# A change to a kernel

A Trainium2 kernel in raw Bass. Each change is traced through the code before it is run; then its result is given, and at the end why.

## The inputs

From the reference program:

~~~python
D_MODEL = 1024
BATCH = 1
SEQ = 1024
DEPTH = 2
N_A_LAYERS = DEPTH // 2
N_B_LAYERS = DEPTH - N_A_LAYERS
PLE_DIM = 256
CONV_WIDTH = 31
CONV_EXPAND = 2
CONV_CH = CONV_EXPAND * D_MODEL
HEAD_DIM = 64
N_HEADS = D_MODEL // HEAD_DIM
ATTN_WIDTH = N_HEADS * HEAD_DIM
DILATION_GROUPS = ((128, 1), (512, 4), (2048, 16))
N_GROUPS = len(DILATION_GROUPS)
ROPE_THETA = 500000.0
ROPE_DIM = HEAD_DIM // 4
EPS = 1e-6
NEG_INF = -1e30
kernel_name = "yoco_conformer_dilated_hybrid"
_drawn_inputs = setup_inputs
def setup_inputs(seed: int = 0) -> dict:
    key = jax.random.key(seed)
    ks = jax.random.split(key, 20)
    f32 = jnp.float32
    def nrm(k, shape, fan_in):
        return jax.random.normal(k, shape, f32) * (fan_in ** -0.5)
    def gain(k, shape):
        return 1.0 + 0.02 * jax.random.normal(k, shape, f32)
    return {
        "x": jax.random.normal(ks[0], (BATCH, SEQ, D_MODEL), f32),
        "p": jax.random.normal(ks[1], (DEPTH, BATCH, SEQ, PLE_DIM), f32),
        "norm_g": gain(ks[2], (DEPTH, D_MODEL)),
        "w_in_a": nrm(ks[3], (N_A_LAYERS, D_MODEL, 3 * CONV_CH), D_MODEL),
        "conv_w": nrm(ks[4], (N_A_LAYERS, CONV_WIDTH, CONV_CH), CONV_WIDTH),
        "conv_b": 0.02 * jax.random.normal(ks[5], (N_A_LAYERS, CONV_CH), f32),
        "ln_g": gain(ks[6], (N_A_LAYERS, CONV_CH)),
        "ln_b": 0.02 * jax.random.normal(ks[7], (N_A_LAYERS, CONV_CH), f32),
        "w_out_a": nrm(ks[8], (N_A_LAYERS, CONV_CH, D_MODEL), CONV_CH),
        "kv_norm_g": gain(ks[9], (D_MODEL,)),
        "w_kv": nrm(ks[10], (D_MODEL, 2 * ATTN_WIDTH), D_MODEL),
        "k_norm_g": gain(ks[11], (HEAD_DIM,)),
        "w_in_b": nrm(ks[12], (N_B_LAYERS, D_MODEL, (N_GROUPS + 1) * ATTN_WIDTH), D_MODEL),
        "q_norm_g": gain(ks[13], (N_B_LAYERS, N_GROUPS, HEAD_DIM)),
        "w_out_b": nrm(ks[14], (N_B_LAYERS, ATTN_WIDTH, D_MODEL), ATTN_WIDTH),
        "ple_norm_g": gain(ks[15], (DEPTH, D_MODEL)),
        "w_ple_gate": nrm(ks[16], (DEPTH, D_MODEL, D_MODEL), D_MODEL),
        "w_ple_proj": nrm(ks[17], (DEPTH, PLE_DIM, D_MODEL), PLE_DIM),
    }
def setup_inputs(seed=0):
    import zlib
    import numpy as np
    out = dict(_drawn_inputs(seed))
    spreads = {}
    factors = {'norm_g': 6.3,
     'conv_b': 4.745,
     'ln_g': 8.0,
     'ln_b': 8.0,
     'kv_norm_g': 8.0,
     'k_norm_g': 8.0,
     'q_norm_g': 8.0,
     'ple_norm_g': 8.0}
    for name, (base, spread) in spreads.items():
        noise = np.random.default_rng([zlib.crc32(name.encode()), seed]).standard_normal(out[name].shape)
        drawn = base * np.exp(spread * noise) if base else spread * noise
        out[name] = __import__('jax').numpy.asarray(drawn.astype(out[name].dtype))
    for name, factor in factors.items():
        out[name] = (out[name] * factor).astype(out[name].dtype)
    return out
~~~

## The kernel

This version passes the check below. Parts that the changes do not touch are left out, as marked.

~~~python
from contextlib import ExitStack
import numpy as np
import concourse.bass as bass
from concourse import mybir
F32 = mybir.dt.float32
F32R = mybir.dt.float32r
BF16 = mybir.dt.bfloat16
ALU = mybir.AluOpType
ACT = mybir.ActivationFunctionType
AX = mybir.AxisListType
P = 128
D = 1024
S = 1024
CH = 2 * D
TAPS = 31
HEAD = 64
ROPE = HEAD // 4
PLE = 256
GROUPS = 3
EPS = 1e-6
HALF = 512
KT = D // P
CT = CH // P
PK = PLE // P
PAIRS = KT
# ... lines 26 to 28 left out
LEAD = 3
# ... lines 30 to 37 left out
B_QG = B_K + KT
B_OUTB = B_QG + 4 * PAIRS
B_PROJ1 = B_OUTB + KT
B_GATE1 = B_PROJ1 + 2
BLOCKS = B_GATE1 + KT
V_NORM = 0
V_PLE = V_NORM + 2 * KT
V_KV = V_PLE + 2 * KT
V_CB = V_KV + KT
V_LNG = V_CB + CT
V_LNB = V_LNG + CT
V_KG = V_LNB + CT
V_QG = V_KG + 1
V_CW = V_QG + GROUPS
VECS = V_CW + CT * TAPS
RES = 4
QB = S // HALF
SPAN = 128
STEPS = [(b, hh, r) for b in range(QB) for hh in range(2) for r in range(RES)]
# ... lines 57 to 62 stand in the diff
    z_dram = nc.dram_tensor("z_dram", (CT * P, S), F32, kind="Internal").ap()
    k_dram = nc.dram_tensor("k_dram", (KT * P, S), F32, kind="Internal").ap()
    v_dram = nc.dram_tensor("v_dram", (KT * P, S), F32, kind="Internal").ap()
    o_dram = nc.dram_tensor("o_dram", (KT * P, S), F32, kind="Internal").ap()
    h_dram = nc.dram_tensor("h_dram", (P, KT * S), F32, kind="Internal").ap()
    with ExitStack() as ctx:
        KB = 1024
        size = 207 * KB + 512
        arena = ctx.enter_context(nc.sbuf_tensor("arena", [P, size], mybir.dt.uint8))
        base = nc.lookup_mloc(arena).addr if False else ARENA_BASE(nc, size)
        def at(name, shape, dt, off):
            n = int(np.prod(shape[1:])) * (2 if dt == BF16 else 4)
            assert off % 32 == 0 and off + n <= size, name
            return nc.alloc_sbuf_tensor_at(name, shape, dt, offset=base + off)
        H_AT, U_AT, Y_AT, W_AT, T_AT = 0, 32 * KB, 96 * KB, 160 * KB, 184 * KB
        H = at("H", [P, KT, S], F32, H_AT)
        U = at("U", [P, 2 * KT, S], F32R, U_AT)
        Y = at("Y", [P, CT, S], F32, Y_AT)
        YR = at("YR", [P, CT, S], F32R, Y_AT)
# ... lines 82 to 118 left out
        obuf = at("obuf", [P, S], F32, H_AT + 28 * KB)
# ... lines 120 to 122 left out
        qbuf = at("qbuf", [P, 2, GROUPS, S], F32, U_AT + 24 * KB)
# ... lines 124 to 126 left out
        psum = ctx.enter_context(nc.psum_tensor("psum", [P, 8 * HALF], F32))
        G = [psum[:, 0:S], psum[:, S:2 * S]]
# ... lines 129 to 132 left out
        PT = psum[:, 5 * HALF:7 * HALF]
        MISC = psum[:, 7 * HALF:8 * HALF]
        def sem(name):
            return ctx.enter_context(nc.semaphore(name))
        w_raw_in = [sem(f"w_raw_in{s}") for s in range(2)]
        w_hi_done = sem("w_hi_done")
        w_hi_side = sem("w_hi_side")
        w_split = sem("w_split")
        zero_set = sem("zero_set")
        gemm_done = sem("gemm_done")
        c_vecs, c_x, c_misc, c_ones = sem("c_vecs"), sem("c_x"), sem("c_misc"), sem("c_ones")
        n_sq, n_log, n_root, n_tmp, n_hi, n_lo = (sem(s) for s in ("n_sq", "n_log", "n_root", "n_tmp", "n_hi", "n_lo"))
        stat0 = sem("stat0")
        sig_ready, glu_ready, conv_step, y_ready = (sem(s) for s in ("sig_ready", "glu_ready", "conv_step", "y_ready"))
        z_ready, z_stored, sq_ready, stat_ready = (sem(s) for s in ("z_ready", "z_stored", "sq_ready", "stat_ready"))
        sums_zero, part_first, prod_ready, part_add, sum_add, sq_add, x_back = (
            sem(s) for s in ("sums_zero", "part_first", "prod_ready", "part_add", "sum_add", "sq_add", "x_back"))
        glu_pad, mean_copied, conv_odd = sem("glu_pad"), sem("mean_copied"), sem("conv_odd")
        ln_step, ln_log, ln_root = sem("ln_step"), sem("ln_log"), sem("ln_root")
        z_back = [sem("z_back0"), sem("z_back1")]
        y_cent, y_norm, y_silu, yz_ready, yz_hi, yz_lo = (sem(s) for s in ("y_cent", "y_norm", "y_silu", "yz_ready", "yz_hi", "yz_lo"))
        h_mix, h_sq, h_stat = sem("h_mix"), sem("h_sq"), sem("h_stat")
        p_in, p_hi, p_lo, proj_done, pp_ready = (sem(s) for s in ("p_in", "p_hi", "p_lo", "proj_done", "pp_ready"))
        gate_sig, gate_mul, h_gate, g_sq, g_stat = (sem(s) for s in ("gate_sig", "gate_mul", "h_gate", "g_sq", "g_stat"))
        v_ready, h_stored, rope_in = (sem(s) for s in ("v_ready", "h_stored", "rope_in"))
        v_stored = [sem("v_stored0"), sem("v_stored1")]
        k_gain, k_sq, k_stat, k_log, k_root, k_chain, k_ready, k_stored = (
            sem(s) for s in ("k_gain", "k_sq", "k_stat", "k_log", "k_root", "k_chain", "k_ready", "k_stored"))
        q_gain, q_sq, q_stat, q_kept, q_log, q_root, q_chain, q_ready = (
            sem(s) for s in ("q_gain", "q_sq", "q_stat", "q_kept", "q_log", "q_root", "q_chain", "q_ready"))
        gate_exp, gate_raw, gate_chain, gate_ready = (
            sem(s) for s in ("gate_exp", "gate_raw", "gate_chain", "gate_ready"))
        kv_in = [sem("kv_in0"), sem("kv_in1")]
        mask_in_s = sem("mask_in_s")
        v_turned, v_tok = sem("v_turned"), sem("v_tok")
        sc_near, sc_ready, sc_max, m_chain, p_part, p_sum = (
# ... lines 169 to 175 stand in the diff
        @block.sync
        def _(sp):
            def load(n, s):
                sp.dma_start(W_raw[:, s, :], w_in[bass.ds(n * P, P), :]).then_inc(w_raw_in[s], 16)
            for s in range(2):
                load(s, s)
            with sp.Fori(1, BLOCKS // 2) as j:
                for s in range(2):
                    sp.wait_ge(w_raw_in[s], j * 16)
                    sp.wait_ge(w_split, j * 2 + (s - 1))
                    load(j * 2 + s, s)
        @block.gpsimd
        def _(pool):
            def split(n, j, s, reuse, before=0):
                pool.wait_ge(w_raw_in[s], (j + 1) * 16)
                if reuse:
                    pool.wait_ge(gemm_done, n - 1)
# ... lines 193 to 195 left out
                pool.tensor_tensor(W_lo[:, s, :], W_raw[:, s, :], W_hi[:, s, :].bitcast(F32),
                                   ALU.subtract).then_inc(w_split, 1)
# ... lines 198 to 214 left out
            def add_channel(c, first):
# ... lines 216 to 218 left out
                pool.tensor_tensor(sum_y[:, :], sum_y[:, :], Y[:, c, :], ALU.add).then_inc(sum_add, 1)
# ... lines 220 to 223 left out
            def low(c, u, d):
                s = (3 * u + 2 + d) % 2
                pool.wait_ge(w_hi_side, c * 3 + (d + 1))
                pool.tensor_tensor(W_lo[:, s, :], W_raw[:, s, :], W_hi[:, s, :].bitcast(F32),
                                   ALU.subtract).then_inc(w_split, 1)
# ... lines 229 to 242 left out
            with pool.Fori(2, CT // 2) as i:
# ... lines 244 to 248 left out
            def center(c):
                pool.tensor_tensor(Y[:, c, :], Y[:, c, :], SIG[:, :], ALU.subtract).then_inc(y_cent, 1)
            pool.wait_ge(mean_copied, 1)
            with pool.Fori(0, CT) as c:
                center(c)
            with pool.Fori((3 * CT + 2) // 2, BLOCKS // 2) as j:
# ... lines 255 to 257 left out
        def _(pe):
            def block_gemm(n, slot, acc, hi, lo, tiles, start=True, stop=True, ready=None):
                pe.wait_ge(w_split, n + 1)
                last = None
                for i, (wk, xk) in enumerate(tiles):
                    if ready is not None:
                        pe.wait_ge(ready[0], ready[1] + i + 1)
                    cols = slice(wk * P, wk * P + P)
                    parts = ((W_hi, hi), (W_hi, lo), (W_lo, hi))
                    for j, (w, x) in enumerate(parts):
                        for h in range(2):
                            half = slice(h * HALF, h * HALF + HALF)
                            last = pe.matmul(acc[:, half], w[:, slot, cols], x[:, xk, half],
                                             start=start and i == 0 and j == 0,
                                             stop=stop and i == len(tiles) - 1 and j == 2)
                return last
# ... lines 274 to 279 stand in the diff
                    last = pe.matmul(acc[:, half], lhsT, squares[:, half], start=start, stop=stop,
                                     skip_group_check=True)
                if signal is not None:
                    last.then_inc(signal, 1)
            pe.wait_ge(c_ones, 3)
            for k in range(KT):
                pe.wait_ge(n_sq, k + 1)
                add_stat(ones_d[:, :], Y[:, k, :], STAT, k == 0, k == KT - 1, stat0)
            def abz(c, par, first):
                if not first:
                    pe.wait_ge(glu_ready, c)
                block_gemm(c * 3, par, G[par], U_hi, U_lo, full,
                           ready=(n_lo, 0) if first else None).then_inc(gemm_done, 1)
                if not first:
                    pe.wait_ge(z_ready, c)
                block_gemm(c * 3 + 1, 1 - par, G[1 - par], U_hi, U_lo, full).then_inc(gemm_done, 1)
                pe.wait_ge(sig_ready, c + 1)
                block_gemm(c * 3 + 2, par, G[par], U_hi, U_lo, full).then_inc(gemm_done, 1)
            abz(0, 0, True)
            abz(1, 1, False)
            with pe.Fori(1, CT // 2) as i:
# ... lines 301 to 307 left out
            def feature_stat(count, squares, signal, start, stop, ready):
                pe.wait_ge(ready, count)
                add_stat(ones_d[:, :], squares, STAT, start, stop, signal)
            lead_acc = (G[0], G[1], E2)
            def out_a_lead():
                for k in range(CT):
                    pe.wait_ge(yz_lo, k + 1)
                    for m in range(LEAD):
# ... lines 316 to 319 left out
                        for j, (w, x) in enumerate(((W_hi, U), (W_hi, YR), (W_lo, U))):
                            for h in range(2):
                                half = slice(h * HALF, h * HALF + HALF)
                                last = pe.matmul(lead_acc[m][:, half], w[:, n % 2, cols], x[:, k, half],
                                                 start=k == 0 and j == 0, stop=k == CT - 1 and j == 2)
                        if at_ % KT == KT - 1:
                            last.then_inc(gemm_done, 1)
            def out_a(m, par):
                pe.wait_ge(h_mix, m - (LEAD - 1) if m < LEAD + 2 else m - 1)
                block_gemm(m * 2 + B_OUTA, 0, G[par], U, YR, full, stop=False).then_inc(gemm_done, 1)
                block_gemm(m * 2 + (B_OUTA + 1), 1, G[par], U, YR, [(k, k + KT) for k in range(KT)],
                           start=False).then_inc(gemm_done, 1)
# ... lines 332 to 343 left out
            def ple(layer, b_proj, b_gate, with_stat):
                done, root = layer * KT, 8 * (1 if layer == 0 else 4)
                for m in range(KT):
                    if m < 2:
                        pe.wait_ge(h_mix, done + KT)
# ... lines 349 to 352 left out
                    last = block_gemm(b_proj + m // 4, m // 4, G[m % 2], YR[:, PK:2 * PK, :],
                                      YR[:, 2 * PK:3 * PK, :], [(m % 4 * PK + k, k) for k in range(PK)])
                    last.then_inc(proj_done, 1)
                    if m % 4 == 3:
                        pe.wait_ge(proj_done, done + m + 1)
                        pe.sem_inc(gemm_done, 1)
                def gate(m, par, lead):
                    if lead:
# ... lines 361 to 363 left out
                    block_gemm(m + b_gate, par, G[par], U_hi, U_lo, full,
                               ready=(n_lo, root) if lead and par == 0 else None).then_inc(gemm_done, 1)
# ... lines 366 to 371 left out
                with pe.Fori(1, KT // 2) as i:
# ... lines 373 to 377 left out
            def value(m, par, lead):
                if lead:
# ... lines 380 to 382 left out
                block_gemm(m + B_V, par, G[par], U_hi, U_lo, full,
                           ready=(n_lo, 16) if lead and par == 0 else None).then_inc(gemm_done, 1)
            value(0, 0, True)
            value(1, 1, True)
            with pe.Fori(1, KT // 2) as i:
# ... lines 388 to 392 left out
            def key(m, par, lead):
                if lead:
# ... lines 395 to 397 left out
                block_gemm(m + B_K, par, G[par], U_hi, U_lo, full).then_inc(gemm_done, 1)
# ... lines 399 to 403 left out
            with pe.Fori(1, KT // 2) as i:
# ... lines 405 to 410 left out
            def project(pair, g, part):
                if part == 0:
                    if g:
                        pe.wait_ge(q_sq, pair * GROUPS + g)
# ... lines 415 to 417 left out
                last = block_gemm(pair * 4 + (B_QG + g), g % 2, G[0], Y_hi, Y_lo, tiles,
                                  start=part == 0, stop=part == 2)
                if part == 2:
                    last.then_inc(gemm_done, 1)
            def query_stats(pair, g):
                pe.wait_ge(q_sq, pair * GROUPS + (g + 1))
                for b in range(QB):
                    for r in range(RES):
                        col = (b * RES + r) * 8 + g
                        last = pe.matmul(MISC[:, col:col + 5:4],
                                         sqr[:, b * HALF + r:b * HALF + HALF:RES], hind[:, :],
                                         start=True, stop=True, skip_group_check=True)
                last.then_inc(q_stat, 1)
            def turn_values(pair, par, rnd):
                vt = vpair[:, par, :]
                bank = (PT[:, 0:HALF], PT[:, HALF:2 * HALF], MISC, PT[:, 0:HALF])[rnd]
                for k in range(4):
                    if rnd < 2:
                        src = vt[:, (rnd * 4 + k) * P:(rnd * 4 + k + 1) * P]
                    else:
                        src = vt[:, (rnd - 2) * HALF + k:(rnd - 2) * HALF + HALF:RES]
                    last = pe.transpose(bank[:, k * P:k * P + P], src, ident[:, :])
                last.then_inc(v_turned, 1)
            def scores(pair, par, s, seen):
# ... lines 442 to 444 left out
                q = [qbuf[rows, par, g, b * HALF + r:b * HALF + HALF:RES] for g in range(GROUPS)]
                n = FAR if b else SPAN
                k0 = b * HALF - (SPAN if b else 0)
# ... lines 448 to 455 left out
                piece(0, kt[:, k0:k0 + HALF], 0, m0, HALF)
                if seen is not None:
                    pe.wait_ge(p_part, seen + 2)
                if b:
                    piece(0, kt[:, k0 + HALF:k0 + NEAR], HALF, m0 + HALF, SPAN)
# ... lines 461 to 463 left out
                last = piece(2, far_keys, C2, RES * NEAR + 2 * FAR - n, n)
                last.then_inc(sc_ready, 1)
            def key_tiles(b):
                return (NEAR if b else HALF) // P, (2 if b else 1)
            def turn_probs(s):
# ... lines 469 to 471 left out
                for j, col in enumerate(cols):
                    last = pe.transpose(PT[:, j * P:j * P + P], prob[:, s % 2, col:col + P], ident[:, :])
                last.then_inc(pt_ready, 1)
            def weigh_values(s):
                b, hh, r = STEPS[s]
                nn, nf = key_tiles(b)
                k0 = (3 if b else 0)
                tiles = [k0 + k for k in range(nn)] + [KT + k * RES + r for k in range(nf)]
                for j, tile in enumerate(tiles):
                    last = pe.matmul(MISC[:, 0:HEAD], probT[:, s % 2, j * P:j * P + P],
                                     vtok[:, tile, hh * HEAD:hh * HEAD + HEAD],
                                     start=j == 0, stop=j == len(tiles) - 1)
                last.then_inc(o_ready, 1)
            def turn_output(pair, b):
# ... lines 486 to 491 stand in the diff
                    if s == 0:
                        pe.wait_ge(kv_in[par], (pair + (2 - par)) * 16)
                        pe.wait_ge(q_ready, pair * GROUPS + GROUPS)
                    scores(pair, par, s, None if first and s == 0 else 3 * (done + s - 1))
                    if s == 2:
                        if not first:
                            pe.wait_ge(v_tok, pair * 4 + 3)
                            turn_output(pair - 1, 1)
                            pe.wait_ge(o_gated, pair * 2)
                        pe.wait_ge(v_tok, pair * 4 + 4)
                    if s >= 2 or not first:
                        pe.wait_ge(pt_copied, done + (s - 1))
                        if s - 2 > 0 or not first:
                            pe.wait_ge(o_tok, done + (s - 2))
                        if s == 11:
                            pe.wait_ge(o_gated, pair * 2 + 1)
                        if project_next and s in (6, 10, 14):
                            pe.wait_ge(q_kept, pair * GROUPS + (GROUPS + (s - 2) // 4))
                        weigh_values((s - 2) % 16)
                    if s == 1:
# ... lines 512 to 518 left out
                        if project_next:
                            project(pair + 1, 0, 0)
                        pe.wait_ge(v_tok, pair * 4 + 1)
                        turn_values(pair, par, 3)
                        pe.wait_ge(v_tok, pair * 4 + 4)
                    if s >= 1 or not first:
                        pe.wait_ge(p_sum, done + s)
                        if s > 1 or not first:
                            pe.wait_ge(pt_copied, done + (s - 1))
                        turn_probs((s - 1) % 16)
                    if s == 10:
                        pe.wait_ge(o_tok, done + 8)
                        pe.wait_ge(o_tok, done + 9)
                        turn_output(pair, 0)
                    if project_next and s % 4 and s != 1:
                        project(pair + 1, s // 4, s % 4 - 1)
# ... lines 535 to 540 stand in the diff
                pe.wait_ge(o_tok, done + 14)
                weigh_values(14)
                pe.wait_ge(p_sum, done + 16)
                turn_probs(15)
# ... lines 545 to 550 stand in the diff
            pe.wait_ge(n_lo, 32)
            for g in range(4):
                if g:
                    pe.wait_ge(q_sq, g)
                block_gemm(B_QG + g, g % 2, G[0], Y_hi, Y_lo, full).then_inc(gemm_done, 1)
                if g < GROUPS:
                    if g:
                        pe.wait_ge(q_kept, g)
                    query_stats(0, g)
            pe.wait_ge(mask_in_s, 16)
            attend(0, 0, True, True)
            attend(1, 1, False, True)
            with pe.Fori(1, PAIRS // 2 - 1) as i:
                for u in range(2):
                    attend(i * 2 + u, u, False, True)
# ... lines 566 to 582 stand in the diff
        @block.scalar
        def _(act):
            act.dma_start(H[:, :, :], xT).then_inc(c_x, 16)
            act.dma_start(vecs[:, :], vecs_in).then_inc(c_vecs, 16)
            act.dma_start(blk[:, :], blk_in).then_inc(c_misc, 16)
            act.dma_start(hind[:, :], hind_in).then_inc(c_misc, 16)
            act.dma_start(ident[:, :], ident_in).then_inc(c_misc, 16)
            act.wait_ge(c_x, 16)
            with act.Fori(0, KT) as k:
                act.activation(Y[:, k, :], H[:, k, :], ACT.Square).then_inc(n_sq, 1)
            def inverse_root(logged, signal, n, src, dst, bias=0.0):
                act.activation(dst, src, ACT.Ln, bias=bias).then_inc(logged, 1)
                act.wait_ge(logged, n)
                act.activation(dst, dst, ACT.Exp, scale=-0.5).then_inc(signal, 1)
            def norm_root(n):
                inverse_root(n_log, n_root, n, STAT, R[:, :], eps_d[:, 0:1])
            def norm_hi(instance, dst):
                with act.Fori(0, KT // 2) as i:
                    for u, scratch in enumerate((TMP, SIG)):
                        act.wait_ge(n_tmp, i * 2 + (8 * instance + u + 1))
                        act.activation(dst[:, i * 2 + u, :], scratch[:, :], ACT.Copy).then_inc(n_hi, 1)
# ... lines 604 to 606 left out
            norm_hi(0, U)
# ... lines 608 to 613 left out
            def side_products(c, par, lo, hi):
                for k in range(lo, hi):
                    if k > 2 or not (isinstance(c, int) and c == 0):
                        act.wait_ge(part_add, c * (SIDE - 1) + (k - 2))
                    act.activation(prod[:, (k + par * (SIDE - 1)) % 2, :], glu[:, par, k:k + S], ACT.Copy,
                                   scale=vec(c * TAPS + (V_CW + k))).then_inc(prod_ready, 1)
            def weights_hi(c, i, u, d):
                off = 3 * u + 2 + d
                act.wait_ge(w_raw_in[off % 2], (i * 3 + (off // 2 + 1)) * 16)
                act.wait_ge(gemm_done, c * 3 + (1 + d))
                act.activation(W_hi[:, off % 2, :], W_raw[:, off % 2, :], ACT.Copy).then_inc(w_hi_side, 1)
            def vec(col):
                return vecs[:, col:col + 1] if isinstance(col, int) else vecs[:, bass.ds(col, 1)]
            def abz(c, i, par, first, warm):
                act.wait_ge(gemm_done, c * 3 + 1)
                if not first:
                    act.wait_ge(glu_ready, c)
                act.activation(SIG[:, :], G[par], ACT.Sigmoid).then_inc(sig_ready, 1)
# ... lines 632 to 637 left out
                act.wait_ge(gemm_done, c * 3 + 3)
                if not first:
                    act.wait_ge(z_stored, c * 16)
                act.activation(TMP[:, :], G[par], ACT.Silu).then_inc(z_ready, 1)
                weights_hi(c, i, par, 2)
                act.wait_ge(z_ready, c + 1)
                act.dma_start(z_dram[bass.ds(c * P, P), :], TMP[:, :]).then_inc(z_stored, 16)
# ... lines 645 to 647 left out
            def channel_square(c, first):
# ... lines 649 to 651 left out
                act.activation(R[:, :], Y[:, c, :], ACT.Square).then_inc(sq_ready, 1)
# ... lines 653 to 657 left out
            with act.Fori(2, CT // 2) as i:
# ... lines 659 to 665 left out
            act.activation(SIG[:, :], STAT, ACT.Copy).then_inc(mean_copied, 1)
            act.activation(TMP[:, :], STAT, ACT.Square).then_inc(mean_copied, 1)
            act.wait_ge(stat_ready, 2)
            act.dma_start(H[:, :, :], xT).then_inc(x_back, 16)
# ... lines 670 to 672 left out
            def z_load(c, par):
                act.dma_start(z_buf[par][:, :], z_dram[bass.ds(c * P, P), :]).then_inc(z_back[par], 16)
            z_load(0, 0)
            z_load(1, 1)
            def ln_silu(c):
                act.wait_ge(y_norm, c + 1)
                act.activation(Y[:, c, :], Y[:, c, :], ACT.Silu, scale=vecs[:, V_LNG + c:V_LNG + c + 1] if isinstance(c, int) else vecs[:, bass.ds(c + V_LNG, 1)],
                               bias=vecs[:, V_LNB + c:V_LNB + c + 1] if isinstance(c, int) else vecs[:, bass.ds(c + V_LNB, 1)]).then_inc(y_silu, 1)
            def ln_hi(c, par, more):
                act.wait_ge(yz_ready, c + 1)
                act.activation(U[:, c, :], Y[:, c, :], ACT.Copy).then_inc(yz_hi, 1)
# ... lines 684 to 686 left out
            with act.Fori(0, CT // 2 - 1) as i:
# ... lines 688 to 693 left out
            def gate_square(m, first):
# ... lines 695 to 697 left out
                act.activation(GLU[:, :], H[:, m, :], ACT.Square).then_inc(g_sq, 1)
            def stream_squares(layer):
                for m in range(KT):
                    act.wait_ge(h_mix, layer * KT + m + 1)
                    if m > 1:
                        act.wait_ge(h_stat, layer * KT + m - 1)
                    act.activation(sq_buf[m % 2][:, :], H[:, m, :], ACT.Square).then_inc(h_sq, 1)
            def ple(layer, instance, with_stat):
                done = layer * KT
                act.wait_ge(gemm_done, (B_PROJ0, B_PROJ1)[layer])
                act.dma_start(Y[:, 0:PK, :], pT[:, layer, :, :]).then_inc(p_in, 16)
                act.wait_ge(p_in, (layer + 1) * 16)
                for k in range(PK):
                    act.activation(YR[:, PK + k, :], Y[:, k, :], ACT.Copy).then_inc(p_hi, 1)
                act.wait_ge(h_stat, done + KT)
                norm_root((2, 4)[layer])
                norm_hi(instance, U)
                for m in range(KT):
                    act.wait_ge(proj_done, done + m + 1)
                    act.activation(Y[:, KT + m, :], G[m % 2], ACT.Copy).then_inc(pp_ready, 1)
                def gate(m, par, first):
                    act.wait_ge(gemm_done, m + ((B_GATE0, B_GATE1)[layer] + 1))
                    if not first:
                        act.wait_ge(gate_mul, m + done)
                    act.activation(SIG[:, :], G[par], ACT.Sigmoid).then_inc(gate_sig, 1)
                def square(m, first):
                    if with_stat:
                        gate_square(m, first)
                    else:
                        act.wait_ge(h_gate, m + (done + 1))
                        act.dma_start(out[:, m, :] if isinstance(m, int) else out[:, bass.ds(m, 1), :],
                                      H[:, m, :] if isinstance(m, int) else H[:, bass.ds(m, 1), :]).then_inc(out_done, 16)
# ... lines 730 to 732 left out
                with act.Fori(1, KT // 2) as i:
# ... lines 734 to 741 left out
            norm_hi(2, U)
            norm_hi(3, YR)
            act.wait_ge(n_lo, 32)
            act.dma_start(h_dram, H[:, :, :].rearrange("p k s -> p (k s)")).then_inc(h_stored, 16)
            v_buf = (TMP, SIG)
            def value(m, j, par, first):
                act.wait_ge(gemm_done, m + (B_V + 1))
                if not first:
                    act.wait_ge(v_stored[par], j * 16)
                act.activation(v_buf[par][:, :], G[par], ACT.Copy).then_inc(v_ready, 1)
                act.wait_ge(v_ready, m + 1)
                act.dma_start(v_dram[bass.ds(m * P, P), :], v_buf[par][:, :]).then_inc(v_stored[par], 16)
            value(0, 0, 0, True)
            value(1, 0, 1, True)
            with act.Fori(1, KT // 2) as i:
# ... lines 757 to 761 left out
            def key(m, par, first):
                act.wait_ge(gemm_done, m + (B_K + 1))
                if not first:
                    act.wait_ge(k_chain, m * 4 - 3)
                act.activation(raw_g[:, :], G[par], ACT.Copy, scale=vecs[:, V_KG:V_KG + 1]).then_inc(k_gain, 1)
                if not first:
                    act.wait_ge(k_stat, m)
                act.activation(sqr[:, :], G[par], ACT.Square).then_inc(k_sq, 1)
# ... lines 770 to 773 left out
            def key_store(m):
                act.wait_ge(k_ready, m + 1)
                act.dma_start(k_dram[bass.ds(m * P, P), :], roped[:, :]).then_inc(k_stored, 16)
# ... lines 777 to 779 left out
            with act.Fori(1, KT // 2) as i:
# ... lines 781 to 787 left out
            act.wait_ge(gemm_done, B_QG)
            act.dma_start(masks[:, :], mask_in).then_inc(mask_in_s, 16)
            def load_pair(pair, par):
                act.dma_start(kpair[:, par, :], k_dram[bass.ds(pair * P, P), :]).then_inc(kv_in[par], 16)
                act.dma_start(vpair[:, par, :], v_dram[bass.ds(pair * P, P), :]).then_inc(kv_in[par], 16)
            load_pair(0, 0)
            load_pair(1, 1)
            def query(pair, g, first):
                act.wait_ge(gemm_done, pair * 4 + (B_QG + g + 1))
                if not first:
                    act.wait_ge(q_chain, pair * 9 + (3 * g - 1))
                    act.wait_ge(q_stat, pair * GROUPS + g)
                act.activation(raw_g[:, :], G[0], ACT.Copy, scale=vecs[:, V_QG + g:V_QG + g + 1]).then_inc(q_gain, 1)
                act.activation(sqr[:, :], G[0], ACT.Square).then_inc(q_sq, 1)
            def query_root(pair, par):
                act.wait_ge(q_kept, pair * GROUPS + GROUPS)
                cols = stat[:, par * 48:par * 48 + 48]
                inverse_root(q_log, q_root, pair + 1, cols, cols, eps_d[:, 1:2])
            def gate_part(pair, par):
                act.wait_ge(gemm_done, pair * 4 + (B_QG + 4))
                act.activation(sg[:, par, :], G[0], ACT.Exp, scale=-1.0).then_inc(gate_exp, 1)
                act.activation(gbuf[:, :], G[0], ACT.Copy).then_inc(gate_raw, 1)
# ... lines 810 to 820 left out
            def copy_turned(pair, s):
# ... lines 822 to 824 left out
                act.activation(probT[:, s % 2, 0:n], PT[:, 0:n], ACT.Copy).then_inc(pt_copied, 1)
            for g in range(GROUPS):
                query(0, g, g == 0)
            query_root(0, 0)
            act.wait_ge(mask_in_s, 16)
            def attend(pair, par, first, project_next, load_next):
                for s in range(16):
                    exps(pair, par, s)
                    if s > 0:
                        copy_turned(pair, s - 1)
                    elif not first:
                        copy_turned(pair - 1, 15)
                    if s == 0:
                        gate_part(pair, par)
                    if project_next and s in (4, 8, 12):
                        query(pair + 1, s // 4 - 1, False)
                    if project_next and s == 14:
                        query_root(pair + 1, 1 - par)
# ... lines 843 to 854 stand in the diff
                for u in range(2):
                    attend(i * 2 + u, u, False, True, True)
# ... lines 857 to 870 stand in the diff
        @block.vector
        def _(dve):
            dve.memset(ones_d[:, :], 1.0 / D).then_inc(c_ones, 1)
            dve.memset(ones_c[:, :], 1.0 / CH).then_inc(c_ones, 1)
            dve.memset(eps_d[:, 0:1], EPS).then_inc(c_ones, 1)
            dve.memset(eps_d[:, 1:2], EPS * HEAD).then_inc(c_ones, 1)
            dve.wait_ge(c_vecs, 16)
            dve.wait_ge(c_ones, 4)
            def vec(col):
                return vecs[:, col:col + 1] if isinstance(col, int) else vecs[:, bass.ds(col, 1)]
            def norm(instance, roots, gain, hi, lo):
                dve.wait_ge(n_root, roots)
                base_n = 8 * instance
                if instance:
                    dve.wait_ge(n_lo, base_n)
                def scaled(k, scratch):
                    dve.scalar_tensor_tensor(out=scratch[:, :], in0=H[:, k, :], scalar=vec(k + gain), in1=R[:, :],
                                             op0=ALU.mult, op1=ALU.mult).then_inc(n_tmp, 1)
                def low(k, scratch):
                    dve.wait_ge(n_hi, k + (base_n + 1))
                    dve.tensor_tensor(lo[:, k, :], scratch[:, :], hi[:, k, :].bitcast(F32),
                                      ALU.subtract).then_inc(n_lo, 1)
                scaled(0, TMP)
                scaled(1, SIG)
                with dve.Fori(0, KT // 2 - 1) as i:
# ... lines 896 to 902 left out
            norm(0, 1, V_NORM, U[:, 0:KT, :], U[:, KT:2 * KT, :])
# ... lines 904 to 906 left out
            def gate_linear(c, par, warm):
                dve.wait_ge(gemm_done, c * 3 + 2)
# ... lines 909 to 912 left out
                dve.tensor_tensor(glu[:, par, PAD:PAD + S], G[1 - par], SIG[:, :], ALU.mult).then_inc(glu_ready, 1)
            def convolve(c, par, first):
# ... lines 915 to 918 left out
                for t in range(MAIN):
# ... lines 920 to 925 left out
                    elif t == MAIN - 1:
                        dve.scalar_tensor_tensor(out=Y[:, c, :], in0=x, scalar=w, in1=acc, op0=ALU.mult,
# ... lines 928 to 933 left out
                dve.tensor_tensor(Y[:, c, :], Y[:, c, :], CONV[0], ALU.add).then_inc(y_ready, 1)
# ... lines 935 to 939 left out
            with dve.Fori(1, CT // 2 - 1) as i:
# ... lines 941 to 948 left out
            dve.tensor_tensor(R[:, :], E2, TMP[:, :], ALU.subtract).then_inc(ln_step, 1)
# ... lines 950 to 953 left out
            def ln_norm(c):
                dve.wait_ge(y_cent, c + 1)
                dve.tensor_tensor(Y[:, c, :], Y[:, c, :], STAT, ALU.mult).then_inc(y_norm, 1)
            def ln_gate(c, j, par):
                dve.wait_ge(y_silu, c + 1)
                dve.wait_ge(z_back[par], j * 16 + 16)
                dve.tensor_tensor(Y[:, c, :], Y[:, c, :], z_buf[par][:, :], ALU.mult).then_inc(yz_ready, 1)
            def ln_low(c):
                dve.wait_ge(yz_hi, c + 1)
                dve.tensor_tensor(YR[:, c, :], Y[:, c, :], U[:, c, :].bitcast(F32), ALU.subtract).then_inc(yz_lo, 1)
# ... lines 964 to 969 left out
            with dve.Fori(1, CT // 2 - 1) as i:
# ... lines 971 to 980 left out
            def residual(layer):
                if layer == 0:
                    dve.wait_ge(x_back, 16)
                for m in range(KT):
                    if layer == 0:
                        done = B_OUTA + max(2 * m + 2, 2 * LEAD)
                        acc = lead_acc[m] if m < LEAD else G[(m - LEAD) % 2]
                    else:
                        done, acc = B_OUTB + m + 1, G[m % 2]
                    dve.wait_ge(gemm_done, done)
                    dve.tensor_tensor(H[:, m, :], H[:, m, :], acc, ALU.add).then_inc(h_mix, 1)
            def ple(layer, instance):
                done = layer * KT
                for k in range(PK):
                    dve.wait_ge(p_hi, layer * PK + k + 1)
                    dve.tensor_tensor(YR[:, 2 * PK + k, :], Y[:, k, :], YR[:, PK + k, :].bitcast(F32),
                                      ALU.subtract).then_inc(p_lo, 1)
                norm(instance, (2, 4)[layer], V_PLE + layer * KT, U[:, 0:KT, :], U[:, KT:2 * KT, :])
                def gate(m, first):
# ... lines 1000 to 1002 left out
                    dve.tensor_tensor(TMP[:, :], SIG[:, :], Y[:, m + KT, :], ALU.mult).then_inc(gate_mul, 1)
                    dve.wait_ge(gate_mul, m + (done + 1))
                    dve.tensor_tensor(H[:, m, :], H[:, m, :], TMP[:, :], ALU.add).then_inc(h_gate, 1)
                gate(0, True)
                with dve.Fori(1, KT) as m:
                    gate(m, False)
            lead_acc = (G[0], G[1], E2)
            residual(0)
            ple(0, 1)
            norm(2, 3, V_KV, U[:, 0:KT, :], U[:, KT:2 * KT, :])
            norm(3, 3, V_NORM + KT, YR[:, 0:KT, :], YR[:, KT:2 * KT, :])
# ... lines 1014 to 1029 left out
            raw_g2 = obuf
# ... lines 1031 to 1034 left out
            with dve.Fori(1, KT) as m:
                key(m, False)
            def query(pair, par, g, part, first):
                q = qbuf[:, par, g, :]
                if part == 0:
                    dve.wait_ge(q_gain, pair * GROUPS + (g + 1))
                    if not first:
                        dve.wait_ge(q_ready, pair * GROUPS + g)
# ... lines 1043 to 1048 left out
                else:
                    dve.wait_ge(q_chain, pair * 9 + (3 * g + 3))
                    dve.tensor_tensor(q, q, shuf[:, :], ALU.add).then_inc(q_ready, 1)
            def keep_stats(pair, par, g):
                dve.wait_ge(q_stat, pair * GROUPS + (g + 1))
                cols = stat[:, par * 48:par * 48 + 48].rearrange("p (t h g) -> p t h g", h=2, g=GROUPS)
                src = MISC[:, 0:64].rearrange("p (t h g) -> p t h g", h=2, g=4)
                dve.tensor_copy(cols[:, :, :, g], src[:, :, :, g]).then_inc(q_kept, 1)
# ... lines 1057 to 1094 left out
                dve.tensor_tensor(prob[:, s % 2, C1:C1 + nf], prob[:, s % 2, C1:C1 + nf],
                                  prob[:, s % 2, C1 + FAR:C1 + FAR + nf], ALU.add).then_inc(p_sum, 1)
                dve.wait_ge(l_chain, pair * 32 + (2 * s + 1))
                dve.reciprocal(lsum[:, s % 2:s % 2 + 1], lsum[:, s % 2:s % 2 + 1]).then_inc(l_chain, 1)
            def output(pair, s):
                b, hh, r = STEPS[s]
                dve.wait_ge(o_ready, pair * 16 + (s + 1))
                dve.wait_ge(l_chain, pair * 32 + (2 * s + 2))
                dve.tensor_scalar(otok[:, b * RES + r, hh * HEAD:hh * HEAD + HEAD], MISC[:, 0:HEAD],
                                  lsum[:, s % 2:s % 2 + 1], None, ALU.mult).then_inc(o_tok, 1)
            def gated(pair, par, b, first):
                dve.wait_ge(ot_ready, pair * 2 + (b + 1))
                if b == 0 and not first:
                    dve.wait_ge(o_stored, pair * 16)
# ... lines 1109 to 1114 stand in the diff
                    query(0, 0, g, q_part, g == 0)
                keep_stats(0, 0, g)
            def attend(pair, par, first, project_next):
                dve.wait_ge(q_root, pair + 1)
                for s in range(16):
                    maxima(pair, par, s, first)
                    if s == 2 and not first:
                        gated(pair - 1, 1 - par, 1, False)
                    if s >= 2:
                        output(pair, s - 2)
                    elif not first:
                        output(pair - 1, 14 + s)
                    if s == 1:
                        for rnd in range(3):
                            values(pair, rnd)
                    add_far(pair, s, first)
                    if s == 0:
                        gate_rest(pair, par, 0)
                    if s == 1:
# ... lines 1134 to 1139 stand in the diff
                        query(pair + 1, 1 - par, s // 4 - 1, s % 4, False)
                    if project_next and s in (5, 9, 13):
                        keep_stats(pair + 1, 1 - par, (s - 5) // 4)
            def finish_attention(pair, par):
# ... lines 1144 to 1149 stand in the diff
                for u in range(2):
                    attend(i * 2 + u, u, False, True)
# ... lines 1152 to 1161 stand in the diff
    return nc.sbuf_base - size
def kernel(x, p, norm_g, w_in_a, conv_w, conv_b, ln_g, ln_b, w_out_a, kv_norm_g, w_kv, k_norm_g,
           w_in_b, q_norm_g, w_out_b, ple_norm_g, w_ple_gate, w_ple_proj):
    import ml_dtypes
    import concourse.bacc as bacc
    from concourse.bass_utils import run_bass_kernel_spmd
    f = np.float32
    def cols(w, n0):
        return w[:, n0:n0 + P].reshape(-1, P, P).transpose(1, 0, 2).reshape(P, -1)
    def proj_blocks(w):
        return [np.concatenate([cols(w, (4 * j + m) * P) for m in range(4)], axis=1) for j in range(2)]
    x, p, norm_g, w_in_a, conv_w, conv_b, ln_g, ln_b, w_out_a, kv_norm_g, w_kv, k_norm_g, w_in_b, \
        q_norm_g, w_out_b, ple_norm_g, w_ple_gate, w_ple_proj = (
            np.asarray(a) for a in (x, p, norm_g, w_in_a, conv_w, conv_b, ln_g, ln_b, w_out_a, kv_norm_g, w_kv,
# ... lines 1176 to 1180 left out
    lead = woa[:, 0:LEAD * P].reshape(CT, P, LEAD, P).transpose(1, 0, 2, 3).reshape(P, 2 * LEAD, KT * P)
    blocks += [lead[:, j] for j in range(2 * LEAD)]
# ... lines 1183 to 1188 left out
    for i in range(PAIRS):
# ... lines 1190 to 1213 left out
    masks = np.full((P, MASKS), -1e30, f)
# ... lines 1215 to 1236 left out
~~~

## The check

Each version is built for the chip and then run in the instruction-level simulator with its race detector on. The run must end, and the outputs must be finite and agree with the reference within bounds. A version can fail by a data race, a semaphore race, a deadlock, NaN or inf, wrong values, a read of memory that it has not written, or a refusal by the build. The simulator fills memory that was never written with NaN and refuses most reads of bytes that still belong to an earlier tile.

## Change 1, to the kernel above

~~~diff
--- before.py
+++ after.py
@@ -57,6 +57,11 @@
 NEAR = HALF + SPAN
 FAR = 2 * SPAN
 MASKS = RES * NEAR + 2 * FAR
+SPLIT = 10
+EARLY = 11
+GONE = 6
+def early_tiles(s):
+    return [k for k in range(KT - 1) if max(k - 1, 0) == s - SPLIT]
 C1 = NEAR
 C2 = 2 * HALF
 def build(nc, xT, pT, vecs_in, w_in, cs_in, ident_in, blk_in, hind_in, mask_in, out):
@@ -169,7 +174,7 @@
             sem(s) for s in ("sc_near", "sc_ready", "sc_max", "m_chain", "p_part", "p_sum"))
         pt_ready, pt_copied, o_ready, l_chain, o_tok = (sem(s) for s in ("pt_ready", "pt_copied", "o_ready", "l_chain", "o_tok"))
         ot_ready, o_gated, o_stored = sem("ot_ready"), sem("o_gated"), sem("o_stored")
-        o_back, h_back, o_hi, o_lo = sem("o_back"), sem("h_back"), sem("o_hi"), sem("o_lo")
+        o_back, h_back, h_rest, o_hi, o_lo = (sem(s) for s in ("o_back", "h_back", "h_rest", "o_hi", "o_lo"))
         out_done = sem("out_done")
         sq_buf = (GLU, SIG)
         block = ctx.enter_context(nc.Block())
@@ -274,6 +279,7 @@
             full = [(k, k) for k in range(KT)]
             U_hi, U_lo = U[:, 0:KT, :], U[:, KT:2 * KT, :]
             Y_hi, Y_lo = YR[:, 0:KT, :], YR[:, KT:2 * KT, :]
+            O_hi, O_lo = Y_lo, Y_hi
             def add_stat(lhsT, squares, acc, start, stop, signal):
                 for h in range(2):
                     half = slice(h * HALF, h * HALF + HALF)
@@ -486,6 +492,12 @@
                 for r in range(RES):
                     last = pe.transpose(MISC[:, r:HALF:RES], otok[:, b * RES + r, :], ident[:, :])
                 last.then_inc(ot_ready, 1)
+            def out_b_part(k0, k1):
+                for m in range(2):
+                    last = block_gemm(B_OUTB + m, m, G[m], O_hi, O_lo, [(k, k) for k in range(k0, k1)],
+                                      start=k0 == 0, stop=k1 == KT, ready=(o_lo, k0))
+                    if k1 == KT:
+                        last.then_inc(gemm_done, 1)
             def attend(pair, par, first, project_next):
                 done = pair * 16
                 for s in range(16):
@@ -535,6 +547,8 @@
                     if project_next and s in (5, 9, 13):
                         pe.wait_ge(o_tok, done + (s - 1))
                         query_stats(pair + 1, (s - 5) // 4)
+                    if not project_next and s >= EARLY:
+                        out_b_part(s - EARLY, s - EARLY + 1)
             def finish_attention(pair):
                 done = pair * 16
                 pe.wait_ge(pt_copied, done + 15)
@@ -545,6 +559,7 @@
                 pe.wait_ge(pt_copied, done + 16)
                 pe.wait_ge(o_tok, done + 15)
                 weigh_values(15)
+                out_b_part(16 - EARLY, KT - 1)
                 pe.wait_ge(o_tok, done + 16)
                 turn_output(pair, 1)
             pe.wait_ge(k_sq, KT)
@@ -566,17 +581,11 @@
             attend(PAIRS - 2, 0, False, True)
             attend(PAIRS - 1, 1, False, False)
             finish_attention(PAIRS - 1)
-            def out_b(m, par, lead):
-                if not lead:
-                    pe.wait_ge(h_mix, m + (KT - 1))
-                block_gemm(m + B_OUTB, par, G[par], U_hi, U_lo, full,
-                           ready=(o_lo, 0) if lead and par == 0 else None).then_inc(gemm_done, 1)
-            pe.wait_ge(o_gated, 2 * PAIRS)
-            out_b(0, 0, True)
-            out_b(1, 1, True)
+            out_b_part(KT - 1, KT)
             stream_stat(0, 1, True)
             for m in range(2, KT):
-                out_b(m, m % 2, False)
+                pe.wait_ge(h_mix, m + (KT - 1))
+                block_gemm(m + B_OUTB, m % 2, G[m % 2], O_hi, O_lo, full).then_inc(gemm_done, 1)
                 stream_stat(m - 1, 1)
             stream_stat(KT - 1, 1, stop=True)
             ple(1, B_PROJ1, B_GATE1, False)
@@ -843,12 +852,29 @@
                     if s == 5 and not first:
                         act.wait_ge(o_gated, pair * 2)
                         act.dma_start(o_dram[bass.ds((pair - 1) * P, P), :], obuf[:, :]).then_inc(o_stored, 16)
+                    if not project_next and s == 7:
+                        act.wait_ge(o_stored, pair * 16)
+                        act.wait_ge(gemm_done, B_OUTB)
+                        act.wait_ge(q_ready, PAIRS * GROUPS)
+                        for k in range(KT - 1):
+                            act.dma_start(Y[:, k, :], o_dram[k * P:k * P + P, :]).then_inc(o_back, 16)
+                        act.dma_start(H[:, 0:GONE, :].rearrange("p k s -> p (k s)"),
+                                      h_dram[:, 0:GONE * S]).then_inc(h_back, 16)
+                    if not project_next and s >= SPLIT:
+                        if s == SPLIT:
+                            act.wait_ge(o_back, (KT - 1) * 16)
+                        for k in early_tiles(s):
+                            act.activation(YR[:, KT + k, :], Y[:, k, :], ACT.Copy).then_inc(o_hi, 1)
+                    if s == 5 and not first:
                         if load_next:
                             load_pair(pair + 1, 1 - par)
             def finish_attention(pair):
                 copy_turned(pair, 15)
                 act.wait_ge(o_gated, pair * 2 + 2)
-                act.dma_start(o_dram[bass.ds(pair * P, P), :], obuf[:, :]).then_inc(o_stored, 16)
+                act.activation(YR[:, 2 * KT - 1, :], obuf[:, :], ACT.Copy).then_inc(o_hi, 1)
+                act.wait_ge(o_lo, KT)
+                act.dma_start(H[:, GONE:KT, :].rearrange("p k s -> p (k s)"),
+                              h_dram[:, GONE * S:KT * S]).then_inc(h_rest, 16)
             attend(0, 0, True, True, True)
             attend(1, 1, False, True, True)
             with act.Fori(1, PAIRS // 2 - 1) as i:
@@ -857,14 +883,6 @@
             attend(PAIRS - 2, 0, False, True, True)
             attend(PAIRS - 1, 1, False, False, False)
             finish_attention(PAIRS - 1)
-            act.wait_ge(o_stored, PAIRS * 16)
-            act.wait_ge(gemm_done, B_OUTB)
-            for k in range(KT):
-                act.dma_start(Y[:, k, :], o_dram[k * P:k * P + P, :]).then_inc(o_back, 16)
-            act.dma_start(H[:, :, :].rearrange("p k s -> p (k s)"), h_dram).then_inc(h_back, 16)
-            act.wait_ge(o_back, KT * 16)
-            with act.Fori(0, KT) as k:
-                act.activation(U[:, k, :], Y[:, k, :], ACT.Copy).then_inc(o_hi, 1)
             stream_squares(1)
             ple(1, 4, False)
             act.wait_ge(out_done, KT * 16)
@@ -1109,6 +1127,9 @@
                 dve.wait_ge(gate_ready, pair + 1)
                 half = slice(b * HALF, b * HALF + HALF)
                 dve.tensor_tensor(obuf[:, half], MISC, sg[:, par, half], ALU.mult).then_inc(o_gated, 1)
+            def output_low(k, src):
+                dve.wait_ge(o_hi, k + 1)
+                dve.tensor_tensor(YR[:, k, :], src, YR[:, KT + k, :].bitcast(F32), ALU.subtract).then_inc(o_lo, 1)
             dve.wait_ge(k_stored, KT * 16)
             for g in range(GROUPS):
                 for q_part in range(4):
@@ -1134,6 +1155,9 @@
                         values(pair, 3)
                     if 2 <= s < 7:
                         gate_rest(pair, par, s - 1)
+                    if not project_next and s >= SPLIT:
+                        for k in early_tiles(s):
+                            output_low(k, Y[:, k, :])
                     if s == 10:
                         gated(pair, par, 0, first)
                     if project_next and s >= 4:
@@ -1144,6 +1168,7 @@
                 output(pair, 14)
                 output(pair, 15)
                 gated(pair, par, 1, False)
+                output_low(KT - 1, obuf[:, :])
             attend(0, 0, True, True)
             attend(1, 1, False, True)
             with dve.Fori(1, PAIRS // 2 - 1) as i:
@@ -1152,10 +1177,8 @@
             attend(PAIRS - 2, 0, False, True)
             attend(PAIRS - 1, 1, False, False)
             finish_attention(PAIRS - 1, 1)
-            with dve.Fori(0, KT) as k:
-                dve.wait_ge(o_hi, k + 1)
-                dve.tensor_tensor(U[:, k + KT, :], Y[:, k, :], U[:, k, :].bitcast(F32), ALU.subtract).then_inc(o_lo, 1)
             dve.wait_ge(h_back, 16)
+            dve.wait_ge(h_rest, 16)
             residual(1)
             ple(1, 4)
 def ARENA_BASE(nc, size):
~~~

### Trace

1. Inventory of the diff.
- Constants: SPLIT=10, EARLY=11, GONE=6, `early_tiles(s)`.
- Semaphores: `h_rest` added.
- PE aliases: `O_hi, O_lo = Y_lo, Y_hi`, so the high parts are YR tiles 8..15 and the low parts YR tiles 0..7.
- PE `out_b_part(k0, k1)`: blocks B_OUTB and B_OUTB+1, W slots 0 and 1, PSUM `G[0]` and `G[1]`, waits on `o_lo`.
- PE last `attend`: one `out_b_part` at each s>=11. `finish_attention`: tiles 5 and 6. Then tile 7 and the ordinary m=2..7.
- ACT last `attend`: at s=7, seven o_dram loads into Y and an h_dram load into H tiles 0..5; at s>=10, copies into YR 8+k. The finish copies from obuf and loads H tiles 6..7.
- DVE: `output_low`, placed at s>=10 and in the finish; the old final loop is removed; a wait on `h_rest` is added.

2. Tile schedule. `early_tiles(10)` gives k=0,1; s=11 gives 2; s=12 gives 3; s=13 gives 4; s=14 gives 5; s=15 gives 6. All seven tiles appear once and in order. ACT raises `o_hi` to 7, DVE raises `o_lo` to 7, and the finish adds the eighth to each. PE at s=11 uses k=0 (`o_lo`>=1), s=15 uses k=4, the finish uses `out_b_part(5, 7)`, and after it k=7 (`o_lo`>=8). The counts agree.

3. Is there a deadlock through the new waits? PE at s=11 needs `o_lo`>=1, which DVE makes at its s=10 from ACT's `o_hi` at s=10. ACT's s=10 needs `o_back`>=112, seven loads times 16, issued at s=7. Those loads need `o_stored`>=112, the seven earlier pairs; the seventh store is issued at s=5 of the same pair. `gemm_done`>=B_OUTB was met by the last query-gate GEMM in the previous pair. No edge points forward, so this closes.

4. Do the weights arrive? `block_gemm` waits `w_split`>=B_OUTB+1 and B_OUTB+2. The split of block B_OUTB+1 waits on `gemm_done`>=B_OUTB, already reached. The next split waits for `gemm_done`>=B_OUTB+1, which only the k1==KT call supplies, so both weight slots stay intact across the seven partial calls. Closed by `pool.wait_ge(gemm_done, n - 1)`.

5. Source bytes. O_hi is written by ACT in YR tiles 8..14 after `gemm_done`>=B_OUTB, so the old Y_lo has no PE readers left. `output_low` writes YR[k] in place over its own source Y[k], after `o_hi` k+1 shows that ACT's read of Y[k] has ended. Whether scratch such as `shuf` or `masks` lies in Y or H is on omitted lines; `q_ready` and GONE address that placement, and it stays unresolved. Tile 7's `obuf` lies at H+28 KiB, H tile 7, and is reloaded only after `o_lo`>=KT, which follows both of its readers.

6. PSUM banks. `G[0]` is banks 0-1, `G[1]` banks 2-3, `PT = psum[:, 5 * HALF:7 * HALF]` banks 5-6, `MISC` bank 7. Where are the scores? Their placement is on omitted lines, but their extent is printed: the near piece reaches column 640, `C1 = NEAR` starts the middle piece, and `C2 = 2 * HALF` starts the far piece of n columns, n=256 when b=1. That is 1280 fp32 columns, which needs three banks.

7. Which three? Projection of the next pair accumulates in `G[0]` across `project(pair + 1, s // 4, s % 4 - 1)`, parts 0..2 of one group being spread over three score steps, so scores cannot use banks 0-1. `turn_probs(s-1)` writes up to seven 128-column tiles into PT after `scores(s)` is issued, without waiting for the readers of `scores(s)`, so banks 5-6 are excluded. MISC receives `weigh_values` in the same interval. Only banks 2, 3 and 4 remain, and two of them are `G[1]`.

8. Does anything keep `out_b_part` m=1 away from live scores? Trace s=11. PE issues `scores(11)` into banks 2-4, raising `sc_ready`. It then waits `pt_copied`>=done+10, `o_tok`>=done+9, `o_gated`>=pair*2+1 and `p_sum`>=done+11. These concern steps up to 10: `p_sum` done+11 is the eleventh sum, that of step 10. `out_b_part(0, 1)` next waits on `o_lo`>=1, which DVE raised during its own s=10, before `maxima(11)`. No wait covers the DVE maxima or ACT exponentials that read the scores of step 11. The guard for those readers is `pe.wait_ge(p_part, seen + 2)` and its omitted companions inside the next `scores` call, after the new GEMM.

9. So at s=11 PE writes `G[1]`, with `start=True`, into banks 2-3 while DVE or ACT may be reading step 11's scores. The Trainium skill's PSUM page says a TensorE write and another engine's read of one bank and quadrant are not arbitrated and raise a collision.
A middle trip, s=13, repeats it: k=2 needs `o_lo`>=3, made at DVE's s=11, so the scores of step 13 are again unguarded. At s=15, k=4 needs `o_lo`>=5, made at s=13.

10. Even with a harmless interleaving the values would break. `scores(12)` overwrites banks 2-3 between the k=0 and k=1 partial sums of m=1, so output block 1 would contain score data. That corruption is PE-to-PE in program order, and it follows the unordered access of step 8. `G[0]` stays free: its last reader, `gate_part`, runs at ACT s=0, ahead of the `o_hi` chain.

11. Remaining places. The residual needs `h_back`, `h_rest` and `gemm_done`; m=2 waits `h_mix`>=9, the first residual addition. The removed `o_gated` wait before `out_b` is replaced through `o_lo`>=8, which follows the final `gated` on DVE.

12. Ranking: the unguarded write of `G[1]` over live score banks at s=11 comes first, present on any schedule because no wait orders it. Wrong sums from step 10 come later. An accumulation-group check is possible but not shown by the printed lines. The forecast is a PSUM data race.

Verdict before the run: it fails with a data race (chance of passing: 6 in 100).

### Result

The version failed with a data race.

~~~text
PsumBankConflict: PSUM bank conflict (core 0): PE WRITE(psum) and the earlier DVE READ(psum) both use PSUM bank 2, partitions 0-31, and nothing orders them: the earlier instruction is DVE instruction #1802 and engine PE is only synchronized with DVE instructions through #1801.
Prior Instruction I-13881 : DVE TensorReduce wait:S[p_part]>=369 out=[dt.float32@small_77_set:[[16, 128], [1, 1]]] in=[dt.float32@psum_set+1024:[[4096, 128], [1, 640]]] op=AluOpType.max axis=AxisListType.X  update:S[m_chain]++1
Current Instruction I-7181 :  PE Matmult wait:S[o_lo]>=1 out=[dt.float32@psum_set+1024:[[4096, 128], [1, 512]]] in=[dt.float32r@YR_52_set+8192:[[16384, 128], [1, 512]], dt.float32r@W_hi_54_set+1024:[[2048, 128], [1, 128]]] start_tensor_calc=True stop_tensor_calc=False tile_size=(128, 128) tile_position=(0, 0) 
~~~

## Trying a fix

Step 8 of the trace found this fault. `PE Matmult wait:S[o_lo]>=1` writes 512 columns at `psum_set+1024`, the start of `G[1]`, while DVE #1802, the 640-column max waiting `p_part`>=369 = 3*(112+11), reads step 11's scores. PE reaches only #1801. Block 1 must wait until the scores end.

~~~diff
--- before.py
+++ after.py
@@ -494,9 +494,8 @@
                 last.then_inc(ot_ready, 1)
             def out_b_part(k0, k1):
-                for m in range(2):
-                    last = block_gemm(B_OUTB + m, m, G[m], O_hi, O_lo, [(k, k) for k in range(k0, k1)],
-                                      start=k0 == 0, stop=k1 == KT, ready=(o_lo, k0))
-                    if k1 == KT:
-                        last.then_inc(gemm_done, 1)
+                last = block_gemm(B_OUTB, 0, G[0], O_hi, O_lo, [(k, k) for k in range(k0, k1)],
+                                  start=k0 == 0, stop=k1 == KT, ready=(o_lo, k0))
+                if k1 == KT:
+                    last.then_inc(gemm_done, 1)
             def attend(pair, par, first, project_next):
                 done = pair * 16
@@ -583,4 +582,5 @@
             finish_attention(PAIRS - 1)
             out_b_part(KT - 1, KT)
+            block_gemm(B_OUTB + 1, 1, G[1], O_hi, O_lo, full).then_inc(gemm_done, 1)
             stream_stat(0, 1, True)
             for m in range(2, KT):
~~~

Block 0 still accumulates early in `G[0]`, last read by `gate_part` at s=0. Block 1 now runs whole in `G[1]` after `finish_attention` and the wait `o_lo`>=8, which follows the final DVE output. `gemm_done` still rises once per block in order, and slot 1 stays intact until block 1 ends. No space is added. The remaining risk is the early loads into `H` and `Y` over scratch placed on left-out lines, which the first error may have hidden. Chance of passing: 77 in 100.

The patched version passed the check.

The message is gone, and the check found no fault in the early loads behind it; the patched version was not run on a chip. The patch cures the fault: no block accumulates in `G[1]` while scores live there. It gives up the overlap of block `B_OUTB + 1` with the last `attend`; block `B_OUTB` keeps its own. Both hunks ran together, so neither is proven alone.

## Why change 1 failed

The deciding rule is the Trainium skill's PSUM page: TensorE and VectorE on one bank and quadrant are not arbitrated. The page reports a collision error and wrong data where the two accesses coincide, so a run on the chip can go wrong; even without a collision the write could replace scores not yet read. Before the change, `pe.wait_ge(o_gated, 2 * PAIRS)` held `out_b` until after the last DVE output.

The trace in hindsight. Steps 6 to 9 decided the verdict and hold. The placement of the scores rested on left-out lines and was inferred; the message confirms the near part at column 1024, while bank 4 for the far part stays inferred. The message names one reader, DVE's max; it says nothing of the ACT exponentials.

Step 10's second fault, score data in the m=1 sums, follows from the printed order but was not run in isolation; the patched version lacks it, since `G[1]` is no longer accumulated across score steps. Step 5's doubt about scratch in Y and H drew no complaint from the simulator in the patched version.

To carry over. When an accumulation is moved early into a loop that uses PSUM for other work, check for each bank of the accumulator both which accesses of other engines are unordered with any of its matmuls, not only the first, and who writes it between the partial sums.
